# A change to a kernel

A Trainium2 kernel in raw Bass. Each change is traced through the code before it is run; then its result is given, and at the end why.

## The inputs

From the reference program:

~~~python
D_MODEL = 1024
BATCH = 1
SEQ = 512
DEPTH = 1
CHUNK = 64
Q_BLOCK = 128
N_MEM = 256
HEAD_DIM = 64
A_HEADS = 4
A_QK_DIM = HEAD_DIM
A_V_DIM = 2 * HEAD_DIM
B_HEADS = 8
B_DIM = HEAD_DIM
B_LEFT_CHUNKS = 8
B_BAND = B_LEFT_CHUNKS + 1
REL_CLIP = 128
C_HEADS = 4
C_DIM = 128
D_FF = 2816
ROPE_THETA = 10000.0
EPS = 1e-6
NEG = -1e30
N_BRANCH = 3
A_Q = A_HEADS * 2 * A_QK_DIM
A_V = A_HEADS * A_V_DIM
B_W = B_HEADS * B_DIM
C_W = C_HEADS * C_DIM
BRANCH_W = 512
IN_COLS = 2 * A_Q + A_V + 3 * B_W + C_W
_first_inputs = first_inputs
_narrow_inputs = first_inputs
MEM_LEN = 256
NSA_HEADS = 16
NSA_KV_GROUPS = 4
NSA_HPG = NSA_HEADS // NSA_KV_GROUPS
CMP_LEN = 32
CMP_STRIDE = 16
CMP_HIDDEN = 256
SEL_BLOCK = 64
SEL_TOPK = 8
WINDOW = 512
ROPE_THETA_2 = 500000.0
ROPE_DIM = HEAD_DIM // 4
RNN_WIDTH = D_MODEL
RNN_BLOCKS = 16
RNN_BLOCK_DIM = RNN_WIDTH // RNN_BLOCKS
CONV_WIDTH = 4
RGLRU_C = 8.0
XATTN_HEADS = 4
XATTN_WIDTH = XATTN_HEADS * HEAD_DIM
D_FF_2 = 4 * D_MODEL
def setup_inputs(seed=0):
    out = dict(first_inputs(seed))
    for name, value in second_inputs(seed + 1).items():
        if name != "x":
            out[name + "_2"] = value
    return out
def setup_inputs(seed=0):
    import zlib
    import numpy as np
    out = dict(_drawn_inputs(seed))
    spreads = {}
    factors = {'mem_2': 8.0,
     'g_mix_2': 8.0,
     'w_in_2': 8.0,
     'cmp_pos_k_2': 8.0,
     'cmp_pos_v_2': 64.0,
     'w_cmp_k1_2': 8.0,
     'w_cmp_k2_2': 8.0,
     'w_cmp_v1_2': 8.0,
     'w_cmp_v2_2': 8.0,
     'conv_w_2': 64.0,
     'conv_b_2': 64.0,
     'w_rg_a_2': 64.0,
     'b_rg_a_2': 64.0,
     'w_rg_i_2': 64.0,
     'b_rg_i_2': 64.0,
     'rg_lambda_2': 64.0,
     'g_mem_2': 8.0,
     'w_mem_kv_2': 8.0,
     'w_xo_2': 8.0,
     'w_o_2': 8.0,
     'g_mlp_2': 64.0,
     'g_final_2': 8.062,
     'w_up_2': 6.456,
     'w_down_2': 5.896}
    for name, (base, spread) in spreads.items():
        noise = np.random.default_rng([zlib.crc32(name.encode()), seed]).standard_normal(out[name].shape)
        drawn = base * np.exp(spread * noise) if base else spread * noise
        out[name] = __import__('jax').numpy.asarray(drawn.astype(out[name].dtype))
    for name, factor in factors.items():
        out[name] = (out[name] * factor).astype(out[name].dtype)
    return out
~~~

## The kernel

This version passes the check below. Parts that the changes do not touch are left out, as marked.

~~~python
import math
from contextlib import ExitStack
import numpy as np
import concourse.bass as bass
from concourse import mybir
F32 = mybir.dt.float32
F32R = mybir.dt.float32r
ACT = mybir.ActivationFunctionType
ALU = mybir.AluOpType
AX = mybir.AxisListType
P = 128
T = 512
TT = T // P
D = 1024
DC = D // P
# ... lines 16 to 26 left out
VEC_COLS = {}
# ... lines 28 to 34 left out
):
    VEC_COLS[_name] = (_at, _n)
    _at += _n
NVEC = _at
CST_COLS = {}
_at = 0
for _name, _n in (
    ("ident", 128), ("mask_chunk", 512), ("mask_causal", 512), ("mask_cmp", 128), ("valid", 4),
# ... lines 43 to 48 left out
def shape_constants():
# ... lines 50 to 52 left out
        at, n = CST_COLS[name]
        out[: a.shape[0], at:at + n] = a.reshape(a.shape[0], n)
    put("ident", np.eye(P, dtype=f))
# ... lines 56 to 81 left out
def build(nc, a, out, stop=None):
    ctx = ExitStack()
    with ctx:
        sem = lambda name: ctx.enter_context(nc.semaphore(name))
        top = [16512]
        peak = [0]
        def place(name, shape, dt=F32, at=None):
            size = 4
            for n in shape[1:]:
                size *= n
            off = top[0] if at is None else at
            t = nc.alloc_sbuf_tensor_at(name, shape, dt, offset=off)
            if at is None:
                top[0] += (size + 31) // 32 * 32
                peak[0] = max(peak[0], top[0])
                assert top[0] <= 229344, (name, top[0])
            return t
        xT_at = top[0]
        xT = place("xT", [P, DC, T])
# ... lines 101 to 106 left out
        vec = place("vec", [P, NVEC])
        ones = place("ones", [P, P])
# ... lines 109 to 113 left out
        st = place("st", [P, 96])
        nst = place("nst", [P, 3, TT, 8])
        eps = place("eps", [P, 1])
# ... lines 117 to 122 left out
        sqb = [place(f"sqb{s}", [P, T]) for s in range(2)]
        acc = place("acc", [P, T])
        htmp = [place(f"htmp{s}", [P, T]) for s in range(2)]
        diag = place("diag", [P, TT, P])
# ... lines 127 to 130 left out
        bias = place("bias", [P, T], at=S_at + 8192)
# ... lines 132 to 136 left out
        def V(name, c=0, n=1):
            at, _ = VEC_COLS[name]
            return vec[:, at + c:at + c + n]
        ident = C("ident")
        memx = [place(f"memx{m}", [P, MT, D]) for m in range(2)]
        mH = [place(f"mH{m}", [P, DC, MEM], F32R) for m in range(2)]
        mL = [place(f"mL{m}", [P, DC, MEM], F32R) for m in range(2)]
        tkM = place("tkM", [P, MT, 512])
        xin = place("xin", [P, TT, D], at=top[0])
        assert top[0] + 16384 <= 229344
        top[0] = arena
        gH = place("gH", [P, 16, T], F32R)
# ... lines 149 to 154 stand in the diff
        QZ = [place(f"QZ{s}", [P, T]) for s in range(4)]
        bias2 = [bias, place("bias1", [P, T])]
        bias_raw = place("bias_raw", [P, 2, T], at=arena + 8 * 2048)
        PT_at = top[0]
        PT = [place(f"PT{s}", [P, TT, T]) for s in range(2)]
# ... lines 160 to 214 left out
        ps = [ctx.enter_context(nc.psum_tensor(f"ps{b}", [P, T], F32)) for b in range(8)]
        cst_in, x_in, mem_in = sem("cst_in"), sem("x_in"), sem("mem_in")
        w_raw = [sem(f"w_raw{s}") for s in range(2)]
        w_hi = [sem(f"w_hi{s}") for s in range(2)]
        w_lo = [sem(f"w_lo{s}") for s in range(2)]
        slot0_used = sem("slot0_used")
        mm_full = [sem(f"mm_full{b}") for b in range(8)]
        mm_free = [sem(f"mm_free{b}") for b in range(8)]
        pool_cst = sem("pool_cst")
        dve_step, act_step = sem("dve_step"), sem("act_step")
        sq_ready, sq_used = sem("sq_ready"), sem("sq_used")
        stat_full, sd_ready, diag_ready, rr_full = sem("stat_full"), sem("sd_ready"), sem("diag_ready"), sem("rr_full")
        h_tmp, h_hi, h_lo = sem("h_tmp"), sem("h_hi"), sem("h_lo")
        g_hi, g_lo, g_prod = sem("g_hi"), sem("g_lo"), sem("g_prod")
        tok_sq, tok_red, tok_sd, tok_ready = sem("tok_sq"), sem("tok_red"), sem("tok_sd"), sem("tok_ready")
        turn_full, turn_free = sem("turn_full"), sem("turn_free")
        def rows(w):
            return w.rearrange("(c p) n -> p c n", p=P)
        def cols_of(w, base, step, n=256):
            return lambda i: rows(w)[:, :, bass.ds(i * step + base, n)]
# ... lines 235 to 244 left out
        def tok_stage(name, its, w, c0, step=512):
            src = [lambda i, h=h: rows(w)[:, 4 * h:4 * h + 4, bass.ds(i * step + c0, 512)] for h in range(2)]
# ... lines 247 to 250 left out
        def down_stage(name, its, w, r0, nk):
            src = [lambda i, s=s: rows(w)[:, r0:r0 + nk, bass.ds(i * 256 + 128 * s, 128)] for s in range(2)]
            stage(name, its, src, [(nk, 128)] * 2, (0, 2), [0, 2])
        def ffn_stages(n, wg, wu, wd):
            for half, (c0, its, nk) in enumerate(((0, 6, 12), (1536, 5, 10))):
# ... lines 256 to 262 left out
        for n, name in enumerate(("aq", "ak", "av", "bq", "bk", "bv", "cq")):
# ... lines 264 to 286 left out
        def loop(eng, n, body):
# ... lines 288 to 290 left out
            else:
                with eng.Fori(0, n) as i:
# ... lines 293 to 297 left out
        NORMS = ("ffn1", "mix", "ffn2", "final", "g_mix", "g_mlp", "g_final")
        NORM = {n: j for j, n in enumerate(NORMS)}
        HSET = {n: j for j, n in enumerate(("ffn1", "mix", "y1", "ffn2", "g_mix", "y2", "g_mlp"))}
        GAIN = {"ffn1": "ffn1_norm", "mix": "mix_norm", "ffn2": "ffn2_norm", "final": "final_norm",
                "g_mix": "g_mix", "g_mlp": "g_mlp", "g_final": "g_final"}
        G0, at = {}, 0
# ... lines 304 to 311 left out
        PREP_N = {n: j for j, n in enumerate(("mk", "aq", "ak", "bq", "bk", "cq"))}
        red0, at = {}, 0
# ... lines 314 to 317 left out
        sp_out, spilled, spill_back = sem("sp_out"), sem("spilled"), sem("spill_back")
        cmp_in, rg_in = sem("cmp_in"), sem("rg_in")
        bias_in = [sem(f"bias_in{h}") for h in range(2)]
        z_in = [sem(f"z_in{m}") for m in range(2)]
        xt_ready, x_turned, mem_norm_ready, mem_lo, mem_turned, mem_hi, mem_sd, mem_sq = (sem(x) for x in (
            "xt_ready", "x_turned", "mem_norm_ready", "mem_lo", "mem_turned", "mem_hi", "mem_sd", "mem_sq"))
        o_hi, o_lo, ox_hi, ox_lo, out_copied, out_turned = (sem(x) for x in ("o_hi", "o_lo", "ox_hi", "ox_lo", "out_copied", "out_turned"))
        cmp_rb, cmp_h, cmp_hid, cmp_o, cmp_copied, cmp_rope, cmp_turn = (sem(x) for x in (
            "cmp_rb", "cmp_h", "cmp_hid", "cmp_o", "cmp_copied", "cmp_rope", "cmp_turn"))
        xp_ready, xc_ready, rg_full, rg_sig, rg_u = (sem(x) for x in ("xp_ready", "xc_ready", "rg_full", "rg_sig", "rg_u"))
        lam_sum, lam_exp, y_done, y1_done, y2_done, merged = (sem(x) for x in ("lam_sum", "lam_exp", "y_done", "y1_done", "y2_done", "merged"))
        xp_zero, sp_in, sp_exp, sp_ready = (sem(x) for x in ("xp_zero", "sp_in", "sp_exp", "sp_ready"))
        rg_a, rg_t, rg_m2, rg_mult = (sem(x) for x in ("rg_a", "rg_t", "rg_m2", "rg_mult"))
        out_ready, acc_zero, qz_zero, vc_done, wrg_zero = (sem(x) for x in ("out_ready", "acc_zero", "qz_zero", "vc_done", "wrg_zero"))
        attn_at = {}
        atc = [0, 0, 0, 0]
        for n, its, steps, turns, maps, groups in (("A", 2, 16, 8, 2, 2), ("B", 4, 8, 8, 4, 1), ("C", 2, 8, 8, 2, 2),
                                                   ("N0", 2, 36, 36, 18, 2), ("N1", 2, 36, 36, 18, 2),
                                                   ("X", 2, 8, 8, 4, 1)):
            staged0 = attn_at[last]["stage0"] + attn_at[last]["its"] if attn_at else 0
            attn_at[n] = dict(its=its, n=steps, S0=atc[0], T0=atc[1], M0=atc[2], O0=atc[3], turns=turns, maps=maps, groups=groups, stage0=staged0)
            last = n
# ... lines 340 to 346 stand in the diff
        S_RING, T_RING, PV_RING, O_RING = 4, 2, 3, 2
        def load_tile(sp, S, i, s):
            nk, nc_ = S["shp"][s]
            dst = wraw[s][:, 0:nk * nc_].rearrange("p (c n) -> p c n", c=nk)
            sp.dma_start(dst, S["src"][s](i)).then_inc(w_raw[s], 16)
        block = ctx.enter_context(nc.Block())
        @block.sync
        def _(sp):
            sp.dma_start(cst[:, :], a["cst"]).then_inc(cst_in, 16)
            sp.dma_start(vec[:, :], a["vec"]).then_inc(cst_in, 16)
            for m, name in enumerate(("mem", "mem_2")):
# ... lines 358 to 372 left out
        def pool_squares(pool, j, first=False):
            pool.wait_ge(sq_ready, 8 * j + 1)
            pool.memset(acc[:, :], 0.0).then_inc(acc_zero, 1)
            pool.wait_ge(acc_zero, j + 1)
            with pool.Fori(0, DC // 2) as i:
                for s in range(2):
                    pool.wait_ge(sq_ready, i * 2 + (8 * j + s + 1))
                    pool.wait_ge(sq_used, i * 2 + (8 * j + s + 2))
                    pool.tensor_tensor(acc[:, :], acc[:, :], sqb[s][:, :], ALU.add).then_inc(sq_used, 1)
        @block.gpsimd
        def _(pool):
            pool.memset(ones[:, :], 1.0).then_inc(pool_cst, 1)
            pool.memset(eps[:, :], EPS).then_inc(pool_cst, 1)
            pool.memset(kcT[:, :, :], 0.0).then_inc(pool_cst, 1)
            pool.memset(vcp[:, :, :], 0.0).then_inc(pool_cst, 1)
            pool.memset(diag[:, 0, 0:2], 0.0).then_inc(sq_used, 2)
            pool_squares(pool, 0)
            if stop == "mk": return
            pool_squares(pool, 1)
            for z in range(4):
                half = slice(64, 128) if z % 2 == 0 else slice(0, 64)
                pool.wait_ge(sq_used, 2 + 16) if z == 0 else pool.wait_ge(qz_zero, z)
                pool.memset(QZ[z][half, :], 0.0).then_inc(qz_zero, 1)
            if stop in ("aq", "ak", "av", "bq"): return
            for h in range(8 + 2):
                if h >= 2:
# ... lines 399 to 403 left out
                    pool.wait_ge(bias_in[h % 2], 16 * (h // 2))
                    pool.tensor_tensor(b[:, :], bias_raw[:, h % 2, :], C("mask_chunk"), ALU.add).then_inc(bias_ready, 1)
                if h < 8:
                    if h >= 2:
                        pool.wait_ge(bias_ready, h - 1)
# ... lines 409 to 418 stand in the diff
                pool.dma_start(w2c[:, m, :, :], a[f"w_cmp_{n}2_2"][0].rearrange("(c p) n -> p c n", p=P)).then_inc(cmp_in, 16)
            for m in range(2):
                for g in range(4):
                    pool.wait_ge(mm_free[2 * m + g // 2], 1 + stages["kc"]["m0"][2 * m + g // 2] + 1)
                    src = kcv[64 * (g % 2):64 * (g % 2) + 64, 2 * m + g // 2, :]
# ... lines 424 to 429 left out
            for m, n in enumerate("ai"):
# ... lines 431 to 445 left out
            pool.dma_start(xT[:, :, :].rearrange("p c t -> p (c t)"), spill).then_inc(spill_back, 16)
            if stop == "wo2": return
            pool_squares(pool, NORM["g_mlp"])
            pool_squares(pool, NORM["g_final"])
        class Order:
            def __init__(self, eng, sem_):
                self.eng, self.sem, self.n, self.i, self.per = eng, sem_, 0, None, 0
            def __call__(self, ins):
                ins.then_inc(self.sem, 1)
                self.n += 1
                self.eng.wait_ge(self.sem, self.n if self.i is None else self.i * self.per + self.n)
            def loop(self, n, per, body):
# ... lines 458 to 462 left out
                else:
                    at = self.n
                    with self.eng.Fori(0, n) as i:
# ... lines 466 to 491 left out
        def step_of(kind, t):
            if kind == "A":
                return t // 8, t % 2, (t % 8) // 2
            if kind == "N":
                pair, x = t // 18, (t % 18) // 2
                return 2 * pair + t % 2, "c" if x == 0 else "s" if x < 5 else "w", (x - 1) % 4 if x else 0
# ... lines 498 to 592 left out
        def act_attention(act, name, o_to):
# ... lines 594 to 596 left out
            def body(i):
                for slot in range(A["n"] + lag - 1):
                    if slot < A["n"]:
# ... lines 600 to 605 left out
                        else:
# ... lines 607 to 609 left out
                            act.activation(S_of(kind, t)[:, 0:n], S_of(kind, t)[:, 0:n], ACT.Exp, bias=st[:, 8 + t % 4:9 + t % 4],
                                           scale=-1.0, accum_out=st[:, 12 + t % 4:13 + t % 4]).then_inc(s_exp, 1)
# ... lines 612 to 653 left out
        def dve_attention(dve, order, name, stage_in, mask_of, gate_of=None):
            kind = name[0]
            A = attn_at[name]
            def body(i):
                stage_in(i)
                for slot in range(A["n"] + 1):
                    if slot < A["n"]:
# ... lines 661 to 665 left out
                        if m == "c":
                            order(dve.tensor_tensor(s_[:, 0:n], ps[4 + t % 4][:, 0:n], C("mask_cmp"), ALU.add))
                            v = s_[:, 0:n].rearrange("p (q k) -> p q k", q=TT)
                            order(dve.tensor_reduce(st[:, 32:36], v, AX.X, ALU.max))
                            dve.tensor_tensor(v, v, st[:, 32:36].unsqueeze(2).broadcast_to([P, TT, NC32]), ALU.subtract).then_inc(s_masked, 1)
                        else:
                            if kind == "B" and qt == 0:
                                dve.wait_ge(bias_ready, i * 2 + (h + 1))
                            dve.sem_inc(s_taken, 1)
                            neg_max = st[:, 8 + t % 4:9 + t % 4]
                            scored = dve.tensor_tensor_reduce(s_[:, 0:n], ps[4 + t % 4][:, 0:n], mask_of(t, n), -1.0,
                                                              0.0 if m == "w" and qt < TT - 1 else 3e38, ALU.add, ALU.min, neg_max)
                            if m == "w" and qt == TT - 1:
                                order(scored)
                                order(dve.tensor_scalar(st[:, 52 + t % 4:53 + t % 4], neg_max, 0.0, None, ALU.min))
# ... lines 681 to 683 left out
                    if t >= 0:
# ... lines 685 to 689 left out
                        if m == "c":
                            v = s_[:, 0:n].rearrange("p (q k) -> p q k", q=TT)
                            order(dve.tensor_reduce(st[:, 36:40], v, AX.X, ALU.add))
                            order(dve.reciprocal(st[:, 40:44], st[:, 36:40]))
                            order(dve.tensor_tensor(st[:, 44:48], st[:, 40:44], gate_of(i, h, m, None), ALU.mult))
                            dve.tensor_tensor(v, v, st[:, 44:48].unsqueeze(2).broadcast_to([P, TT, NC32]), ALU.mult).then_inc(s_norm, 1)
                        else:
                            if m == "w":
                                order(dve.scalar_tensor_tensor(st[:, 12 + c:13 + c], st[:, 48 + c:49 + c], C("pads")[:, qt:qt + 1],
                                                               st[:, 12 + c:13 + c], ALU.mult, ALU.add))
                            order(dve.reciprocal(st[:, 16 + c:17 + c], st[:, 12 + c:13 + c]))
                            if kind == "A" and m == 1:
                                order(dve.tensor_tensor(st[:, 16 + c:17 + c], st[:, 16 + c:17 + c], gs[:, 3:4], ALU.mult))
                                dve.scalar_tensor_tensor(s_[:, 0:n], s_[:, 0:n], st[:, 16 + c:17 + c], S_of(kind, t - 1)[:, 0:n],
                                                         ALU.mult, ALU.add).then_inc(s_norm, 1)
                            elif kind == "N":
                                dve.tensor_scalar(s_[:, 0:n], s_[:, 0:n], st[:, 16 + c:17 + c], gate_of(i, h, m, qt),
                                                  ALU.mult, ALU.mult).then_inc(s_norm, 1)
                            else:
                                dve.tensor_scalar(s_[:, 0:n], s_[:, 0:n], st[:, 16 + c:17 + c], None, ALU.mult).then_inc(s_norm, 1)
# ... lines 710 to 720 left out
        def pe_cols(pe, S, banks, rh, rl, ready, n=T, fresh=False):
            def body(i, chunks_outside=False):
                for s in range(2):
# ... lines 724 to 729 left out
                    if chunks_outside and s == 0:
                        for b in banks[s]:
                            pe.wait_ge(mm_free[b], free_before(S, b, i))
                        for kc in range(nk):
                            ready(pe, s, kc)
                            for g, b in enumerate(banks[s]):
# ... lines 736 to 739 left out
                    for g, b in enumerate(banks[s]):
# ... lines 741 to 746 left out
            if fresh:
# ... lines 748 to 751 left out
                else:
                    with pe.Fori(1, S["its"]) as i:
# ... lines 754 to 756 left out
        def pe_toks(pe, S, i, lh, ll, ready, tiles=TT, fresh=False):
            for s in range(2):
                pe.wait_ge(w_lo[s], i + (S["k0"] + 1))
                outside = fresh and s == 0
                for n in range(4 * tiles):
# ... lines 762 to 767 left out
                    a_, b_ = lh[:, kc, t * P:(t + 1) * P], ll[:, kc, t * P:(t + 1) * P]
                    wh, wl = whi[s][:, k * 512:(k + 1) * 512], wlo[s][:, k * 512:(k + 1) * 512]
                    mm = mm3(pe, ps[t][:, :], a_, b_, wh, wl, kc == 0, kc == 7)
# ... lines 771 to 774 left out
        def pe_norm(pe, name):
            j = NORM[name]
            pe.wait_ge(sq_used, 2 + 8 * (j + 1))
            for q in range(TT):
                mm = pe.matmul(ps[4][:, q:q + 1], acc[:, q * P:(q + 1) * P], ones[:, 0:1], start=True, stop=True)
# ... lines 780 to 785 stand in the diff
                pe.wait_ge(mm_free[1], free_after(stages["m2"], 1, 0))
            elif name == "oa":
                pe.wait_ge(oa_ready, 4)
            else:
                pe.wait_ge(tok_ready, t0 + tiles)
            for c in range(nchunks):
                if c0 + c >= 4:
                    pe.wait_ge(turn_free, c0 + c - 3)
                for t in range(tiles):
                    mm = pe.transpose(ps[4 + (c0 + c) % 4][:, t * P:(t + 1) * P], cols(t, c), ident)
                mm.then_inc(turn_full, 1)
        def hset_ready(name):
            j = HSET[name]
            def ready(pe, s, kc):
                if s == 0 or kc >= 4:
                    pe.wait_ge(h_lo, 8 * j + kc + 1)
# ... lines 802 to 821 left out
        def pv_a(i, m, src, ob):
            for q in range(TT):
                for kc in range(q + 1):
                    mm = nc.tensor.matmul(ob[:, q * P:(q + 1) * P], src[:, kc, q * P:(q + 1) * P],
                                          Vt[:, kc, bass.ds((i * 2 + m) * P, P)], start=kc == 0, stop=kc == q)
# ... lines 827 to 852 left out
        def pe_compress(pe):
# ... lines 854 to 869 left out
            for aa in range(2):
                mm = pe.transpose(ps[6][:, 256 + aa * NC32:256 + aa * NC32 + NCMP],
                                  kct[:, 2 * aa:2 * aa + 2, :].rearrange("p g d -> p (g d)"), ident[0:NCMP, 0:NCMP])
# ... lines 873 to 882 left out
        def _(pe):
            pe.wait_ge(cst_in, 32)
            pe.wait_ge(x_in, 32)
            for c in range(DC):
                if c >= 2:
                    pe.wait_ge(xt_ready, c - 1)
                for t in range(TT):
                    mm = pe.transpose(ps[6 + c % 2][:, t * P:(t + 1) * P], xin[:, t, c * P:(c + 1) * P], ident)
                mm.then_inc(x_turned, 1)
            for m in range(2):
                pe.wait_ge(mem_norm_ready, m + 1)
                for c in range(0, DC, 2):
# ... lines 895 to 897 left out
                    for d in range(2):
                        for t in range(MT):
                            mm = pe.transpose(ps[n % 4][:, (2 * d + t) * P:(2 * d + t + 1) * P],
                                              memx[m][:, t, (c + d) * P:(c + d + 1) * P], ident)
# ... lines 902 to 914 left out
            pe_norm(pe, "ffn1")
            if stop == "up10": return
            pe_ffn(pe, 1, "ffn1")
            pe_norm(pe, "mix")
# ... lines 919 to 946 left out
                        pe_.wait_ge(o_lo, 4 * n + kc + 1)
                pe_cols(pe, stages[f"gate{n}"], QUAD,
                        lambda i, s, kc, n=n: hH[:, kc, :] if s == 0 else oH[n % 2][:, kc, :],
                        lambda i, s, kc, n=n: hL[:, kc, :] if s == 0 else oL[n % 2][:, kc, :], ready)
            pe_cols(pe, stages["wo"], QUAD, hh, hl, hset_ready("y1"), fresh=True)
# ... lines 952 to 959 stand in the diff
            pe_compress(pe)
            if stop == "xr": return
            pe_cols(pe, stages["xr"], QUAD, hh, hl, no_wait)
            pe_rg(pe)
# ... lines 964 to 989 left out
            for t in range(TT):
                mm = pe.transpose(ps[3][:, t * 48:(t + 1) * 48], ngT[:, t * P:(t + 1) * P], ident[0:48, 0:48])
# ... lines 992 to 1015 left out
            pe_norm(pe, "g_mlp")
# ... lines 1017 to 1019 left out
            pe_norm(pe, "g_final")
            for c in range(DC):
                pe.wait_ge(h_tmp, 8 * 6 + c + 1)
                if c >= 2:
                    pe.wait_ge(out_copied, c - 1)
                for t in range(TT):
                    mm = pe.transpose(ps[6 + c % 2][:, t * P:(t + 1) * P], htmp[c % 2][:, t * P:(t + 1) * P], ident)
                mm.then_inc(out_turned, 1)
        def act_norm_scale(act, name):
            j = NORM[name]
            act.wait_ge(stat_full, j + 1)
            act.activation(st[:, 0:4], ps[4][:, 0:4], ACT.Sqrt, bias=eps[:, 0:1], scale=1.0 / D).then_inc(sd_ready, 1)
        def act_hset(act, name, src_ready, src):
            j = HSET[name]
            for c in range(DC):
                src_ready(c)
                act.activation(hH[:, c, :], src(c), ACT.Copy).then_inc(h_hi, 1)
        def act_norm(act, name):
            act_norm_scale(act, name)
            j = NORM[name]
            act_hset(act, name, lambda c: act.wait_ge(h_tmp, 8 * j + c + 1), lambda c: htmp[c % 2][:, :])
        def act_sq(act, j, c, i=0):
            act.wait_ge(sq_used, i * 2 + (8 * j + c + 1))
            act.activation(sqb[c % 2][:, :], xT[:, i * 2 + c, :], ACT.Square).then_inc(sq_ready, 1)
        def act_ffn_up(act, n, half):
            S = stages[f"up{n}{half}"]
            g0 = G0[f"{n}{half}"]
            def body(i):
# ... lines 1048 to 1050 left out
                    act.activation(act_t[g][:, :], ps[g][:, :], ACT.Silu).then_inc(mm_free[g], 1)
                act_split(act, S, 0, i)
                for g in range(2):
                    act.wait_ge(mm_free[2 + g], free_after(S, 2 + g, i))
                    act.activation(gH[:, i * 2 + g, :], prod[g][:, :], ACT.Copy).then_inc(g_hi, 1)
# ... lines 1056 to 1067 stand in the diff
                body(S["its"] - 1)
            else:
                loop(act, S["its"], body)
        def act_quad(act, name, evac, after=None):
            S = stages[name]
# ... lines 1073 to 1081 left out
        def act_tok_norm(act, name, tiles, heads, tkb):
# ... lines 1083 to 1085 left out
            act.wait_ge(sq_used, 2 + 8 * (1 if name == "mk" else NORM["mix"] + 1))
            for t in range(tiles):
# ... lines 1088 to 1090 left out
                act.activation(sqb[t % 2][:, :], ps[t][:, :], ACT.Square).then_inc(tok_sq, 1)
# ... lines 1092 to 1094 left out
            for t in range(tiles):
                act.wait_ge(tok_red, r0 + t + 1)
                act.activation(nst[:, 1, t, 0:heads], nst[:, 0, t, 0:heads],
                               ACT.Sqrt, bias=eps[:, 0:1], scale=heads / 512.0).then_inc(tok_sd, 1)
            if name == "cq":
                act_split(act, S, 1, 0)
        def act_turned(act, name, n, dst, scale=1.0, w=T):
            _, c0 = PREP[name]
            for c in range(n):
                act.wait_ge(turn_full, c0 + c + 1)
                act.activation(dst(c), ps[4 + (c0 + c) % 4][:, 0:w], ACT.Copy, scale=scale).then_inc(turn_free, 1)
# ... lines 1106 to 1112 left out
        def _(act):
# ... lines 1114 to 1117 left out
            for m in range(2):
                for t in range(MT):
                    order(act.activation(prod_junk[:, 0:D], memx[m][:, t, :], ACT.Square, accum_out=st[:, 64 + 2 * m + t:65 + 2 * m + t]))
                act.activation(st[:, 68 + 2 * m:70 + 2 * m], st[:, 64 + 2 * m:66 + 2 * m], ACT.Sqrt, bias=eps[:, 0:1], scale=1.0 / D).then_inc(mem_sd, 1)
            for c in range(DC):
                act.wait_ge(xt_ready, c + 1)
                act_sq(act, 0, c)
# ... lines 1125 to 1127 left out
            for m in range(2):
                for c in range(DC):
                    n = 4 * m + c // 2
                    act.wait_ge(mem_turned, n + 1)
                    act.activation(mH[m][:, c, :], ps[n % 4][:, (c % 2) * MEM:(c % 2 + 1) * MEM], ACT.Copy,
                                   scale=V("mem_norm" if m == 0 else "g_mem", c)).then_inc(mem_hi, 1)
# ... lines 1134 to 1138 left out
            act_turned(act, "mk", 4, lambda c: mkT[:, c, :], V("c_k"), MEM)
# ... lines 1140 to 1147 left out
            act_norm(act, "ffn1")
            if stop == "up10": return
            for half in range(2):
                act_ffn_up(act, 1, half)
                act_down(act, f"dn1{half}", NORM["mix"] if half else None)
            act.wait_ge(lam_sum, 1)
            act.activation(lamw[:, 2:4], lamw[:, 0:2], ACT.Exp).then_inc(lam_exp, 1)
            act_norm(act, "mix")
            if stop == "aq": return
            for n, name in enumerate(("aq", "ak")):
# ... lines 1158 to 1167 left out
            act.activation(oas[:, 1, :, :], oas[:, 0, :, :], ACT.Sqrt, bias=eps[:, 0:1], scale=1.0 / P).then_inc(oa_sd, 1)
            for n, name in enumerate(("bq", "bk")):
# ... lines 1170 to 1177 left out
            act_turned(act, "bk", 4, lambda c: KT[:, c, :], V("b_k"))
# ... lines 1179 to 1193 left out
            for n in range(3):
                S = stages[f"gate{n}"]
                def body(i, S=S, n=n):
                    for g in range(2):
                        act.wait_ge(mm_full[g], full(S, g, i))
                        act.wait_ge(mm_free[2 + g], free_before(S, 2 + g, i))
                        act.activation(sg[g][:, :], ps[g][:, :], ACT.Sigmoid,
                                       bias=vec[:, bass.ds(i * 2 + (VEC_COLS["b_gate"][0] + 8 * n + g), 1)]).then_inc(mm_free[g], 1)
# ... lines 1202 to 1206 left out
            j = HSET["y1"]
            def y_ready(c):
                act.wait_ge(y_done, c + 1)
            act_hset(act, "y1", y_ready, lambda c: y[:, c, :])
            def resid_evac(name, j):
                S = stages[name]
                def evac(i, b):
                    act.wait_ge(mm_free[b], free_after(S, b, i))
                    act.wait_ge(sq_used, 8 * j + 4 * i + b + 1)
                    act.activation(sqb[b % 2][:, :], xT[:, 4 * i + b, :], ACT.Square).then_inc(sq_ready, 1)
                return evac
            act_quad(act, "wo", resid_evac("wo", NORM["ffn2"]))
            if stop == "up20": return
            act_norm(act, "ffn2")
            for half in range(2):
# ... lines 1222 to 1231 stand in the diff
            act_quad(act, "gr", lambda i, b: act.activation(gg[:, 4 * i + b, :], ps[b][:, :], ACT.Gelu_apprx_tanh).then_inc(mm_free[b], 1))
            for m in range(2):
                for hc in range(2):
                    act.wait_ge(cmp_h, 2 * m + hc + 1)
# ... lines 1236 to 1254 left out
            act.activation(sp8[:, 1, :], sp8[:, 0, :], ACT.Exp, scale=-1.0).then_inc(sp_exp, 1)
            for c in range(DC):
                for m, (t, n) in enumerate(((rg, "b_rg_a"), (gi, "b_rg_i"))):
                    act.wait_ge(rg_full, 2 * c + m + 1)
                    act.activation(t[:, c, :], ps[4 + 2 * (c % 2) + m][:, :], ACT.Sigmoid, bias=V(n, c)).then_inc(rg_sig, 1)
            act.wait_ge(sp_ready, 1)
            act.wait_ge(rg_sig, 16)
            for c in range(DC):
                act.activation(av[:, c, :], rg[:, c, :], ACT.Exp, scale=sp8[:, 6, c:c + 1]).then_inc(rg_a, 1)
                act.wait_ge(rg_a, c + 1)
                act.activation(rg[:, c, :], rg[:, c, :], ACT.Tanh, scale=sp8[:, 7, c:c + 1]).then_inc(rg_t, 1)
# ... lines 1266 to 1273 left out
            for c in range(DC):
                act.wait_ge(rg_m2, c + 1)
                act.activation(rg[:, c, :], rg[:, c, :], ACT.Sqrt).then_inc(rg_mult, 1)
# ... lines 1277 to 1284 left out
            for n, name in enumerate(("ksv", "kwv")):
# ... lines 1286 to 1295 left out
            for g in range(2):
                act.wait_ge(mm_full[g], full(S, g, 0))
                act.activation(qx[:, g, :], ps[g][:, :], ACT.Copy, scale=0.125).then_inc(mm_free[g], 1)
# ... lines 1299 to 1321 left out
            act_hset(act, "y2", lambda c: act.wait_ge(y2_done, c + 1), lambda c: yacc[:, c, :])
            if stop == "wo2": return
            act.wait_ge(spill_back, 16)
            act_quad(act, "wo2", resid_evac("wo2", NORM["g_mlp"]))
            act_norm(act, "g_mlp")
            for half in range(2):
# ... lines 1328 to 1343 left out
                act_down(act, f"md{half}", NORM["g_final"] if half else None)
# ... lines 1345 to 1348 left out
        def dve_norm_scale(dve, order, name):
            j = NORM[name]
            dve.wait_ge(sd_ready, j + 1)
            order(dve.reciprocal(st[:, 4:8], st[:, 0:4]))
            dve.tensor_tensor(diag[:, :, :], ident.unsqueeze(1).broadcast_to([P, TT, P]),
                              st[:, 4:8].unsqueeze(2).broadcast_to([P, TT, P]), ALU.mult).then_inc(diag_ready, 1)
            dve.wait_ge(rr_full, j + 1)
        def dve_lo(dve, j, c, src):
            dve.wait_ge(h_hi, 8 * j + c + 1)
# ... lines 1358 to 1363 stand in the diff
                    if c >= 2:
                        dve.wait_ge(h_lo, 8 * j + c - 1)
                    dve.scalar_tensor_tensor(htmp[c % 2][:, :], xT[:, c, :], V(GAIN[name], c), ps[5][:, :],
                                             ALU.mult, ALU.mult).then_inc(h_tmp, 1)
                if c:
                    dve_lo(dve, j, c - 1, htmp[(c - 1) % 2][:, :])
# ... lines 1370 to 1383 left out
        def dve_down(dve, key, scale):
            S = stages[key]
            def body(i):
                for s in range(2):
                    dve.wait_ge(mm_full[2 * s], full(S, 2 * s, i))
                    x_ = xT[:, i * 2 + s, :]
                    dve.scalar_tensor_tensor(x_, ps[2 * s][:, :], scale, x_, ALU.mult, ALU.add).then_inc(mm_free[2 * s], 1)
# ... lines 1391 to 1405 left out
        def dve_tok_norm(dve, order, name, tiles, heads, tkb, rope=None):
# ... lines 1407 to 1410 left out
            for t in range(tiles):
                dve.wait_ge(tok_sq, r0 + t + 1)
                dve.tensor_reduce(nst[:, 0, t, 0:heads], sqb[t % 2][:, :].rearrange("p (h d) -> p h d", h=heads), AX.X, ALU.add).then_inc(tok_red, 1)
            if name != "cq":
                dve_split(dve, S, 1, 0)
            for t in range(tiles):
                dve.wait_ge(tok_sd, r0 + t + 1)
                order(dve.reciprocal(nst[:, 2, t, 0:heads], nst[:, 1, t, 0:heads]))
                dve.wait_ge(mm_free[t], free_after(S, t, 0))
                v = tkb[:, t, :].rearrange("p (h d) -> p h d", h=heads)
                r = nst[:, 2, t, 0:heads].unsqueeze(2).broadcast_to([P, heads, d])
                if rope is None:
                    dve.tensor_tensor(v, v, r, ALU.mult).then_inc(tok_ready, 1)
                else:
                    order(dve.tensor_tensor(v, v, r, ALU.mult))
                    c_ = rtab[:, rope, t, :].unsqueeze(1).broadcast_to([P, heads, HD])
                    s_ = rtab[:, rope + 1, t, :].unsqueeze(1).broadcast_to([P, heads, HD])
# ... lines 1428 to 1432 left out
                    dve.tensor_tensor(v, t1, t2, ALU.add).then_inc(tok_ready, 1)
            if name == "cq":
                dve_split(dve, S, 1, 0)
        def dve_tok_rope(dve, order, name, stage_name, i):
            S = stages[stage_name]
            for t in range(TT):
# ... lines 1439 to 1441 left out
                c_ = C("cosN")[:, 8 * t:8 * t + 8].unsqueeze(1).broadcast_to([P, 8, 8])
                s_ = C("sinN")[:, 8 * t:8 * t + 8].unsqueeze(1).broadcast_to([P, 8, 8])
                for n, (x_, f_) in enumerate(((x1, c_), (x2, s_), (x2, c_), (x1, s_))):
# ... lines 1445 to 1447 left out
                dve.tensor_tensor(x2, rn[2][:, :, :], rn[3][:, :, :], ALU.add).then_inc(tok_ready, 1)
# ... lines 1449 to 1452 left out
        def _(dve):
            order = Order(dve, dve_step)
            for b in range(8):
                dve.memset(st[:, 80 + b:81 + b], 0.0).then_inc(mm_free[b], 1)
            dve.memset(st[:, 88:89], 0.0).then_inc(t_free, T_RING)
            dve.memset(st[:, 89:90], 0.0).then_inc(pv_done, PV_RING)
            dve.memset(st[:, 90:91], 0.0).then_inc(o_free, O_RING)
            dve.memset(st[:, 91:92], 0.0).then_inc(g_prod, 2)
            dve.wait_ge(cst_in, 32)
# ... lines 1462 to 1467 stand in the diff
            dve.tensor_reduce(lamw[:, 1:2], V("lam", 128, 64), AX.X, ALU.add).then_inc(lam_sum, 1)
            for m in range(2):
                dve.wait_ge(mem_sd, m + 1)
                order(dve.reciprocal(st[:, 72 + 2 * m:74 + 2 * m], st[:, 68 + 2 * m:70 + 2 * m]))
                for t in range(MT):
                    ins = dve.tensor_scalar(memx[m][:, t, :], memx[m][:, t, :], st[:, 72 + 2 * m + t:73 + 2 * m + t], None, ALU.mult)
                ins.then_inc(mem_norm_ready, 1)
            for c in range(DC):
                dve.wait_ge(x_turned, c + 1)
                dve.tensor_copy(xT[:, c, :], ps[6 + c % 2][:, :]).then_inc(xt_ready, 1)
# ... lines 1478 to 1480 left out
            for m in range(2):
                for c in range(DC):
                    n = 4 * m + c // 2
                    dve.wait_ge(mem_hi, 2 * n + 2)
                    dve.scalar_tensor_tensor(mL[m][:, c, :], ps[n % 4][:, (c % 2) * MEM:(c % 2 + 1) * MEM],
                                             V("mem_norm" if m == 0 else "g_mem", c), f32(mH[m][:, c, :]),
# ... lines 1487 to 1493 left out
            dve_norm(dve, order, "ffn1")
# ... lines 1495 to 1500 left out
            dve.tensor_scalar(gs[:, 3:4], lamw[:, 4:5], -LAMBDA_INIT, None, ALU.add)
            dve_norm(dve, order, "mix")
            if stop == "aq": return
            cos_, sin_ = (C(n).rearrange("p (q d) -> p q d", q=TT) for n in ("cosA", "sinA"))
            for r, (n, scale) in enumerate((("a_qg", HD ** -0.5), ("a_kg", 1.0))):
                g_ = lambda a_, b_: V(n, a_, b_).unsqueeze(1).broadcast_to([P, TT, b_])
                if scale != 1.0:
                    order(dve.tensor_scalar(V(n, 0, 64), V(n, 0, 64), scale, None, ALU.mult))
# ... lines 1509 to 1511 left out
            for r, name in enumerate(("aq", "ak")):
# ... lines 1513 to 1532 left out
            order(dve.reciprocal(oas[:, 2, :, :], oas[:, 1, :, :]))
            dve.wait_ge(o_free, O_RING + attn_at["B"]["O0"])
            for h in range(4):
                v = oT[:, h, :].rearrange("p (q d) -> p q d", q=TT)
                dve.tensor_tensor(v, v, oas[:, 2, h, :].unsqueeze(2).broadcast_to([P, TT, P]), ALU.mult).then_inc(oa_ready, 1)
# ... lines 1538 to 1543 left out
            def stage_b(i):
# ... lines 1545 to 1548 left out
                dve.tensor_copy(vst[:, :, :], Vt[:, :, bass.ds(i * P, P)]).then_inc(staged, 1)
# ... lines 1550 to 1553 left out
            def stage_c(i):
                dve.wait_ge(pv_done, M_(attn_at["C"], i, 0) + PV_RING)
                for h in range(2):
                    dve.tensor_copy(QZ[h][:, :], QT[:, i * 2 + h, :])
                    ins = dve.tensor_copy(vst[:, 2 * h:2 * h + 2, :], mv[:, :, bass.ds((i * 2 + h) * P, P)])
# ... lines 1559 to 1567 left out
            for n in range(3):
                S = stages[f"gate{n}"]
                def body(i, S=S, n=n):
                    dve_split(dve, S, 0, i)
                    for g in range(2):
# ... lines 1573 to 1577 left out
                        if n:
                            dve.wait_ge(mm_free[2 + g], free_after(S, 2 + g, i))
                            ins = dve.tensor_tensor(yc, yc, gt[g][:, :], ALU.add)
# ... lines 1581 to 1586 left out
            for c in range(DC):
                dve_lo(dve, HSET["y1"], c, y[:, c, :])
            def resid(name):
                S = stages[name]
                def work(i, b):
                    dve.wait_ge(mm_full[b], full(S, b, i))
                    x_ = xT[:, 4 * i + b, :]
                    dve.tensor_tensor(x_, ps[b][:, :], x_, ALU.add).then_inc(mm_free[b], 1)
                return work
            dve_quad(dve, "wo", resid("wo"))
            if stop == "up20": return
            dve_norm(dve, order, "ffn2")
# ... lines 1599 to 1608 stand in the diff
            def blocks(m):
                dve.wait_ge(z_in[m], 16 * 8)
                for k in range(16):
                    if m and not k:
                        dve.wait_ge(cmp_h, 2)
                    dve.tensor_scalar(RB[:, k, :, :], Z[m][:, :, 2 * k:2 * k + 16 * (NCMP - 1) + 1:16],
                                      V("pos_k" if m == 0 else "pos_v", k), None, ALU.add).then_inc(cmp_rb, 1)
# ... lines 1616 to 1619 left out
            c_ = C("cosC")[0:NCMP, :].unsqueeze(1).broadcast_to([NCMP, 4, 8])
            s_ = C("sinC")[0:NCMP, :].unsqueeze(1).broadcast_to([NCMP, 4, 8])
            r_ = [crn[:, n, :, :] for n in range(4)]
            for n, (x_, f_) in enumerate(((x1, c_), (x2, s_), (x2, c_), (x1, s_))):
# ... lines 1624 to 1626 left out
            dve.tensor_tensor(x2, r_[2], r_[3], ALU.add).then_inc(cmp_rope, 1)
# ... lines 1628 to 1632 left out
            order(dve.tensor_scalar(L(5), V("rg_lambda", 0, 8), -1.0, None, ALU.mult))
            dve.tensor_tensor(L(0), L(5), V("rg_lambda", 0, 8), ALU.max).then_inc(sp_in, 1)
            def conv(i, b):
                c = 4 * i + b
                dve.wait_ge(mm_free[b], free_after(stages["xr"], b, i))
                w = lambda k: V("conv_w", 8 * k + c)
                order(dve.tensor_scalar(xc[:, c, :], xp[c % 2][:, 0:T], w(0), V("conv_b", c), ALU.mult, ALU.add))
                for k in range(1, 4):
                    ins = dve.scalar_tensor_tensor(xc[:, c, :], xp[c % 2][:, k:T + k], w(k), xc[:, c, :], ALU.mult, ALU.add)
# ... lines 1642 to 1646 left out
            order(dve.tensor_scalar(L(2), L(1), 2.0, None, ALU.add))
            order(dve.reciprocal(L(3), L(2)))
            order(dve.tensor_tensor(L(2), L(1), L(3), ALU.mult))
            order(dve.tensor_tensor(L(3), L(2), L(2), ALU.mult))
            order(dve.tensor_scalar(L(4), L(3), 1.0 / 17, 1.0 / 15, ALU.mult, ALU.add))
            for k in (13, 11, 9, 7, 5, 3, 1):
                order(dve.tensor_tensor(L(4), L(4), L(3), ALU.mult))
                order(dve.tensor_scalar(L(4), L(4), 1.0 / k, None, ALU.add))
# ... lines 1655 to 1657 left out
            order(dve.tensor_tensor(L(4), L(4), L(5), ALU.add))
# ... lines 1659 to 1663 left out
            for c in range(DC):
                dve.wait_ge(rg_t, c + 1)
                order(dve.tensor_tensor(rt2[c % 2][:, :], av[:, c, :], av[:, c, :], ALU.mult))
                dve.scalar_tensor_tensor(rg[:, c, :], rt2[c % 2][:, :], 1.0, rg[:, c, :], ALU.add, ALU.mult).then_inc(rg_m2, 1)
# ... lines 1668 to 1673 left out
            for c in range(DC):
                dve.wait_ge(rg_mult, c + 1)
                order(dve.tensor_tensor(gi[:, c, :], gi[:, c, :], rg[:, c, :], ALU.mult))
                order(dve.tensor_tensor_scan(rg[:, c, :], av[:, c, :], gi[:, c, :], 0.0, ALU.mult, ALU.add))
# ... lines 1678 to 1688 left out
            order(dve.tensor_tensor(ng[:, :, 0:48:3], ng[:, :, 0:48:3], C("valid").unsqueeze(2).broadcast_to([P, TT, 16]), ALU.mult))
# ... lines 1690 to 1712 left out
            def merge(S, used, src, last):
                def work(i, b):
# ... lines 1715 to 1718 left out
                    ins = dve.tensor_tensor(yacc[:, c, :], yacc[:, c, :], src[:, c, :], ALU.add)
# ... lines 1720 to 1753 left out
            for c in range(DC):
                if c >= 2:
                    dve.wait_ge(out_turned, c - 1)
                dve.scalar_tensor_tensor(htmp[c % 2][:, :], xT[:, c, :], V("g_final", c), ps[5][:, :], ALU.mult, ALU.mult).then_inc(h_tmp, 1)
# ... lines 1758 to 1760 left out
def lay_out(inputs):
    arrays = {n: np.ascontiguousarray(inputs[n]) for n in _INS}
    vec = np.zeros((P, NVEC), np.float32)
    def put(name, a):
        at, n = VEC_COLS[name]
# ... lines 1766 to 1783 left out
    at = np.clip(np.arange(P)[:, None] + T - P - np.arange(T)[None, :], -P, P) + P
# ... lines 1785 to 1798 left out
~~~

## The check

Each version is built for the chip and then run in the instruction-level simulator with its race detector on. The run must end, and the outputs must be finite and agree with the reference within bounds. A version can fail by a data race, a semaphore race, a deadlock, NaN or inf, wrong values, a read of memory that it has not written, or a refusal by the build. The simulator fills memory that was never written with NaN and refuses most reads of bytes that still belong to an earlier tile. The race detector takes semaphore waits and drains, with what follows from them, as order. Queue order serves between TensorE's matmuls and transposes, except in the row-tile case below; on another engine it does not order a compute instruction's write after an earlier compute instruction's read, whatever the distance. It also counts as data races, when nothing orders them, two engines on one PSUM bank and 32-partition quadrant, reads included; two matmuls from different row tiles of one tiling mode into one bank and quadrant; and two Pool instructions in which different Q7 cores both read or both write the same 16 partitions, the cores being counted from each operand's start partition. A wait on an engine's compute instruction covers its earlier compute instructions. Most reads of SBUF or PSUM bytes last written under another tensor's name are refused, padding included.

## Change 1, to the kernel above

~~~diff
--- before.py
+++ after.py
@@ -149,6 +149,7 @@
         gL = place("gL", [P, 16, T], F32R)
         act_t = [place(f"act_t{s}", [P, T]) for s in range(2)]
         prod = [place(f"prod{s}", [P, T]) for s in range(2)]
+        acc_g = place("acc_g", [P, T])
         prod_junk = place("junk", [P, D], at=norm_at + 4096 + 2048)
         top[0] = arena
         oT = place("oT", [P, 12, T])
@@ -340,7 +341,7 @@
             atc = [atc[0] + its * steps, atc[1] + its * turns, atc[2] + its * maps, atc[3] + its * groups]
         s_full, s_taken, s_masked, s_exp, s_norm = (sem(x) for x in ("s_full", "s_taken", "s_masked", "s_exp", "s_norm"))
         t_full, t_free, pv_done, o_free, staged = (sem(x) for x in ("t_full", "t_free", "pv_done", "o_free", "staged"))
-        bias_ready = sem("bias_ready")
+        bias_ready, pair_ready = sem("bias_ready"), sem("pair_ready")
         oa_sq, oa_sd, oa_ready = (sem(x) for x in ("oa_sq", "oa_sd", "oa_ready"))
         for n, per in (("A", 24), ("B", 8), ("C", 8), ("N0", 76), ("N1", 76), ("X", 8)):
             attn_at[n]["order"] = per
@@ -409,10 +410,17 @@
                     pool.dma_start(bias_raw[:, h % 2, :], a["rel"][h]).then_inc(bias_in[h % 2], 16)
             if stop in ("gate0", "wo"): return
             pool_squares(pool, NORM["ffn2"])
-            pool_squares(pool, NORM["final"])
-            pool_squares(pool, NORM["g_mix"])
+            pool.wait_ge(sq_ready, 8 * NORM["final"] + 1)
+            for m, a_ in enumerate((acc, acc_g)):
+                pool.memset(a_[:, :], 0.0).then_inc(acc_zero, 1)
+                pool.wait_ge(acc_zero, NORM["final"] + 1 + m)
+            with pool.Fori(0, DC) as i:
+                for s, a_ in enumerate((acc, acc_g)):
+                    pool.wait_ge(sq_ready, i * 2 + (8 * NORM["final"] + s + 1))
+                    pool.wait_ge(sq_used, i * 2 + (8 * NORM["final"] + s + 2))
+                    pool.tensor_tensor(a_[:, :], a_[:, :], sqb[s][:, :], ALU.add).then_inc(sq_used, 1)
             if stop == "kc": return
-            pool.wait_ge(h_lo, 8 * (HSET["g_mix"] + 1))
+            pool.wait_ge(h_tmp, 8 * (NORM["g_mix"] + 1))
             pool.dma_start(spill, xT[:, :, :].rearrange("p c t -> p (c t)")).then_inc(spilled, 16)
             for m, n in enumerate("kv"):
                 pool.dma_start(w1c[m][:, :, :], a[f"w_cmp_{n}1_2"][0].rearrange("(m p) n -> p m n", p=P)).then_inc(cmp_in, 16)
@@ -780,6 +788,16 @@
             mm.then_inc(stat_full, 1)
             pe.wait_ge(diag_ready, j + 1)
             pe.matmul(ps[5][:, :], ones[:, :], diag[:, :, :].rearrange("p a b -> p (a b)"), start=True, stop=True).then_inc(rr_full, 1)
+        def pe_norm_pair(pe):
+            j = NORM["g_mix"]
+            pe.wait_ge(sq_used, 2 + 8 * (j + 1))
+            for m, a_ in enumerate((acc, acc_g)):
+                for q in range(TT):
+                    mm = pe.matmul(ps[4 + 3 * m][:, q:q + 1], a_[:, q * P:(q + 1) * P], ones[:, 0:1], start=True, stop=True)
+                mm.then_inc(stat_full, 1)
+            for m in range(2):
+                pe.wait_ge(diag_ready, j + m)
+                pe.matmul(ps[5 + m][:, :], ones[:, :], diag[:, :, :].rearrange("p a b -> p (a b)"), start=True, stop=True).then_inc(rr_full, 1)
         def pe_turn(pe, name, cols, nchunks, tiles=TT, src=None):
             t0, c0 = PREP[name]
             if name == "m2":
@@ -952,8 +970,7 @@
             if stop == "up20": return
             pe_norm(pe, "ffn2")
             pe_ffn(pe, 2, "ffn2")
-            pe_norm(pe, "final")
-            pe_norm(pe, "g_mix")
+            pe_norm_pair(pe)
             if stop == "kc": return
             pe_cols(pe, stages["kc"], QUAD, hh, hl, hset_ready("g_mix"), fresh=True)
             pe_cols(pe, stages["gr"], QUAD, hh, hl, no_wait)
@@ -1056,12 +1073,19 @@
                 act_split(act, S, 1, i)
             loop(act, S["its"], body)
         def act_down(act, key, j=None):
+            pair = j == NORM["final"]
             S = stages[key]
             def body(i):
                 for s in range(2):
                     if j is not None:
                         act.wait_ge(mm_free[2 * s], free_after(S, 2 * s, i))
-                        act_sq(act, j, s, i)
+                        if pair:
+                            for m in range(2):
+                                act.wait_ge(sq_used, i * 4 + (8 * j + 2 * s + m + 1))
+                                gain = {"scale": vec[:, bass.ds(i * 2 + (VEC_COLS["final_norm"][0] + s), 1)]} if m else {}
+                                act.activation(sqb[m][:, :], xT[:, i * 2 + s, :], ACT.Square, **gain).then_inc(sq_ready, 1)
+                        else:
+                            act_sq(act, j, s, i)
                     act_split(act, S, s, i)
             if S["name"] == LAST:
                 loop(act, S["its"] - 1, body)
@@ -1222,10 +1246,9 @@
                 act_ffn_up(act, 2, half)
                 act_down(act, f"dn2{half}", NORM["final"] if half else None)
             act_norm_scale(act, "final")
-            for c in range(DC):
-                act.wait_ge(h_tmp, 8 * NORM["final"] + c + 1)
-                act_sq(act, NORM["g_mix"], c)
-            act_norm(act, "g_mix")
+            act.wait_ge(pair_ready, 1)
+            act.activation(st[:, 56:60], st[:, 60:64], ACT.Sqrt, bias=eps[:, 0:1], scale=1.0 / D).then_inc(sd_ready, 1)
+            act_hset(act, "g_mix", lambda c: act.wait_ge(h_tmp, 8 * NORM["final"] + c + 1), lambda c: htmp[c % 2][:, :])
             if stop == "kc": return
             act_quad(act, "kc", lambda i, b: act.activation(kcv[:, b, :], ps[b][:, :], ACT.Copy).then_inc(mm_free[b], 1))
             act.wait_ge(spilled, 16)
@@ -1358,6 +1381,8 @@
             dve.tensor_tensor(hL[:, c, :], src, f32(hH[:, c, :]), ALU.subtract).then_inc(h_lo, 1)
         def dve_norm(dve, order, name):
             dve_norm_scale(dve, order, name)
+            dve_norm_chunks(dve, name)
+        def dve_norm_chunks(dve, name):
             j = HSET[name]
             for c in range(DC + 1):
                 if c < DC:
@@ -1462,6 +1487,7 @@
             dve.tensor_scalar(gs[:, 0:1], V("a_sub"), 1.0 - LAMBDA_INIT, None, ALU.mult)
             dve.tensor_scalar(gs[:, 1:2], V("b_q"), HD ** -0.5, None, ALU.mult)
             dve.tensor_scalar(gs[:, 2:3], V("c_q"), P ** -0.5, None, ALU.mult)
+            dve.tensor_tensor(V("g_mix", 0, 8), V("g_mix", 0, 8), V("final_norm", 0, 8), ALU.mult)
             order(dve.tensor_tensor(V("lam", 0, 64), V("lam", 0, 64), V("lam", 64, 64), ALU.mult))
             order(dve.tensor_tensor(V("lam", 128, 64), V("lam", 128, 64), V("lam", 192, 64), ALU.mult))
             dve.tensor_reduce(lamw[:, 0:1], V("lam", 0, 64), AX.X, ALU.add)
@@ -1599,10 +1625,25 @@
             for half in range(2):
                 dve_ffn_up(dve, 2, half)
                 dve_down(dve, f"dn2{half}", 0.5)
-            dve_norm_scale(dve, order, "final")
+            j = NORM["final"]
+            dve.wait_ge(sd_ready, j + 1)
+            order(dve.reciprocal(st[:, 4:8], st[:, 0:4]))
+            dve.wait_ge(stat_full, j + 2)
+            order(dve.tensor_tensor(st[:, 60:64], ps[7][:, 0:4], st[:, 4:8], ALU.mult))
+            dve.tensor_tensor(st[:, 60:64], st[:, 60:64], st[:, 4:8], ALU.mult).then_inc(pair_ready, 1)
+            dve.wait_ge(sd_ready, j + 2)
+            order(dve.reciprocal(st[:, 76:80], st[:, 56:60]))
+            order(dve.tensor_tensor(st[:, 76:80], st[:, 76:80], st[:, 4:8], ALU.mult))
+            for m, at in enumerate((76, 4)):
+                if m:
+                    dve.wait_ge(rr_full, j + 1)
+                dve.tensor_tensor(diag[:, :, :], ident.unsqueeze(1).broadcast_to([P, TT, P]),
+                                  st[:, at:at + 4].unsqueeze(2).broadcast_to([P, TT, P]), ALU.mult).then_inc(diag_ready, 1)
+            dve_norm_chunks(dve, "g_mix")
+            dve.wait_ge(rr_full, j + 2)
+            dve.wait_ge(h_lo, 8 * (HSET["g_mix"] + 1))
             for c in range(DC):
-                dve.scalar_tensor_tensor(xT[:, c, :], xT[:, c, :], V("final_norm", c), ps[5][:, :], ALU.mult, ALU.mult).then_inc(h_tmp, 1)
-            dve_norm(dve, order, "g_mix")
+                dve.scalar_tensor_tensor(xT[:, c, :], xT[:, c, :], V("final_norm", c), ps[6][:, :], ALU.mult, ALU.mult).then_inc(h_tmp, 1)
             if stop == "kc": return
             for s in range(2):
                 dve_split(dve, stages["kc"], s, 0)
~~~

### Trace

1. The hunks in order.
- SBUF: `acc_g` [P,512], 2048 B, in the arena after `prod`.
- Semaphore `pair_ready`.
- Pool: two `pool_squares` become one 8-trip loop over `acc` and `acc_g`. The spill waits on `h_tmp` instead of `h_lo`.
- PE: `pe_norm_pair` writes ps[4], ps[7], ps[5] and ps[6], and touches `stat_full`, `diag_ready` and `rr_full`.
- PE call site replaced.
- `act_down`: two squares per chunk, the second scaled by `final_norm`.
- ACT: second Sqrt from st 60:64 into 56:60, then `act_hset`.
- DVE: `dve_norm_chunks` split out.
- DVE: gain product into V("g_mix").
- DVE: scale chain in st 4:8, 60:64 and 76:80, two diags, chunks, then the xT update from ps[6].

2. Space. gH and gL take 65536 B, and act_t and prod 8192 B, so `acc_g` covers arena+73728 to arena+75776. The total cannot be formed because the start of the arena is left out. Is `acc_g` written before it is read? `pool.memset(a_[:, :], 0.0)` covers all of it under that name. The printed overlays oT (24576 B), QZ, bias1 and PT end at arena+51200, so they do not meet it. Arena tensors in lines 160 to 214 are not printed, so a value living through ffn2 in those bytes cannot be excluded.

3. Do earlier users of those bytes finish before the memset? Pool waits `sq_ready` >= 25. The ACT square that raises it follows `mm_free` from the DVE of dn21, which follows PE. Earlier compute of the three engines is covered. The printed Pool DMAs that load weights into the arena come after `h_tmp` >= 40, which follows PE's read of `acc_g` through `stat_full`. Closed for printed accesses.

4. Squares. NORM final = 3 and g_mix = 4. ACT index k = 4i+2s+m, with wait `sq_used` >= 24+k+1. Pool index k = 2i+s, with waits `sq_ready` >= 24+k+1 and `sq_used` >= 24+k+2. The seed is 2.
- First trip: k=0 on ACT needs 25 and 26 stands; Pool needs `sq_ready` 25 and `sq_used` 26, and leaves 27.
- Middle: k=7 on ACT (i=1, s=1, m=1) needs 32, meaning square 5 has been consumed, the last user of sqb[1]. Pool at i=3, s=1 needs 32 and 33.
- Last: k=15 on ACT needs 40. Pool needs 40 and 41, and leaves 42.

PE waits 2+8*5 = 42. Parity matches, since sqb[m] and sqb[s] both go by k%2. Even k goes to `acc` (x squared), odd k to `acc_g` (gained).

5. `acc_zero`: three earlier norms leave 3. The memsets wait 4 and 5, and g_mlp (j=5) waits 6. Each add sees the memset and its predecessor complete by explicit waits. All Pool operands of the new code start at partition 0 with full height, so their core shares coincide. Can the `acc` memset overtake PE's ffn2 read? `stat_full`, then ACT, DVE, the ffn2 work and `sq_ready` 25 order it.

6. The scaled Square takes `vec[:, bass.ds(i * 2 + (VEC_COLS["final_norm"][0] + s), 1)]`, a [P,1] fp32 pointer. The Trainium skill's ScalarE page allows per-partition scale, applied before the function, so the result is (g·x)². The chunk index i*2+s matches xT. For dn11 j is 1, and for the first halves None, so `pair` is false there. The final_norm columns are not modified anywhere printed.

7. PSUM. PE puts sums in ps[4] with `stat_full` 4 and in ps[7] with `stat_full` 5. ACT reads ps[4] after 4 while PE writes ps[7], another bank. DVE reads ps[7] after `dve.wait_ge(stat_full, j + 2)` = 5. Each instruction has one PSUM input. Could an old reader of ps[6] or ps[7] be open? Their reads precede the `sq_used` 42 chain, which passes through both engines.

8. Scale chain. `sd_ready` 4 gives reciprocal r1 in st 4:8, ordered. st 60:64 = ps[7]*r1, ordered, then *r1, raising `pair_ready` to 1. ACT waits 1, writes st 56:60 and raises `sd_ready` to 5. DVE waits 5, forms r2 in 76:80, ordered, then *r1, ordered. Columns: mem statistics use 64 to 75, the seeds 80 to 91, the window minimum 52 to 55. Printed uses of 56:64 and 76:80 are only the new ones. ACT cannot block here: `pair_ready` needs `sd_ready` 4, which ACT's first Sqrt raises before this wait, and `stat_full` 5, which PE raises before it waits on any diag.

9. Diags. The first (at=76) raises `diag_ready` to 4. PE with j=4, m=0 waits 4, writes ps[5] and raises `rr_full` to 4. DVE waits `rr_full` 4 before overwriting diag, which closes the write-after-read. The second raises 5, PE waits 5, writes ps[6] and gives `rr_full` 5. PE's ps[6] write beside DVE's ps[5] reads is on different banks. The next norm expects 6 for `diag_ready`, `rr_full`, `sd_ready` and `stat_full`; all stand at 5 beforehand.

10. Chunks. HSET g_mix = 4. `h_tmp` stands at 24 after ffn2, so chunks raise 25 to 32. ACT waits 8*3+c+1: c=0 needs 25, c=4 needs 29, c=7 needs 32. `h_hi` and `h_lo` run 33 to 40, as `dve_lo` and `hset_ready` expect. Reuse of htmp: at c=2 DVE waits `h_lo` 33, the lo of chunk 0, which itself followed ACT's read. The lag loop runs to DC, so `h_lo` reaches 40.

11. The late xT update is a same-engine write after read. Queue order would not serve, but `dve.wait_ge(h_lo, 8 * (HSET["g_mix"] + 1))` = 40 covers every chunk read, and ACT's squares precede `sd_ready`. The updates raise `h_tmp` 33 to 40. Pool's spill waits 8*5 = 40, the last update, so the DMA reads finished xT. Because DVE passed `h_lo` 40 first, the old protection is also kept. g_mlp waits from 41 and PE's output stage from 49, both consistent.

12. Does PE reuse ps[6] in `pe_compress` before DVE has read it? DVE issues the kc `dve_split` after the updates, and in the printed token form PE waits `w_lo` before its stage. The `pe_cols` wait is in a left-out line, but this `dve_split` makes the weights of the gr stage, and PE issues the gr matmuls, which need them, before `pe_compress`.

13. Values. With r1 = rsqrt(mean x² + eps), the normalised stream is x·r1·gf. Its mean square is r1²·sum((gf·x)²)/D, which `scale=1.0 / D` and eps then complete. The chunk is x·(gm·gf)·(r1·r2). The product `dve.tensor_tensor(V("g_mix", 0, 8), ...)` follows `cst_in` 32 and precedes the read by many DVE waits. xT gets x·gf·r1 from ps[6]. This is algebraically equal; only rounding moves.

14. Weighing. No printed line yields a fault. The riskiest access is the late in-place xT write with the moved spill, closed by `h_lo` 40 and `h_tmp` 40. What remains is the unseen layout under `acc_g` and rounding. The forecast is a pass.

Verdict before the run: it passes the check (chance of passing: 86 in 100).

### Result

The version passed the check.

## Why change 1 passed

A near version failed with a data race:

~~~text
PsumBankConflict: PSUM bank conflict (core 0): Activation READ(ps4) and the earlier PE WRITE(ps4) both use PSUM bank 4, partitions 0-31, and nothing orders them: the earlier instruction is PE instruction #5595 and engine Activation is only synchronized with PE instructions through #5591.
Prior Instruction I-4087 :  PE Matmult out=[dt.float32@ps4_set+7:[[512, 128], [1, 1]]] in=[dt.float32@ones_60_set:[[128, 128], [1, 1]], dt.float32@acc_g_101_set+384:[[512, 128], [1, 128]]] start_tensor_calc=True stop_tensor_calc=True tile_size=(128, 128) tile_position=(0, 0)  update:S[stat_full]++1
[cut]
~~~

From that version to this one:

~~~diff
--- before.py
+++ after.py
@@ -794,5 +794,5 @@
             for m, a_ in enumerate((acc, acc_g)):
                 for q in range(TT):
-                    mm = pe.matmul(ps[4][:, 4 * m + q:4 * m + q + 1], a_[:, q * P:(q + 1) * P], ones[:, 0:1], start=True, stop=True)
+                    mm = pe.matmul(ps[4 + 3 * m][:, q:q + 1], a_[:, q * P:(q + 1) * P], ones[:, 0:1], start=True, stop=True)
                 mm.then_inc(stat_full, 1)
             for m in range(2):
@@ -1247,5 +1247,4 @@
                 act_down(act, f"dn2{half}", NORM["final"] if half else None)
             act_norm_scale(act, "final")
-            act.wait_ge(stat_full, NORM["g_mix"] + 1)
             act.wait_ge(pair_ready, 1)
             act.activation(st[:, 56:60], st[:, 60:64], ACT.Sqrt, bias=eps[:, 0:1], scale=1.0 / D).then_inc(sd_ready, 1)
@@ -1631,5 +1630,5 @@
             order(dve.reciprocal(st[:, 4:8], st[:, 0:4]))
             dve.wait_ge(stat_full, j + 2)
-            order(dve.tensor_tensor(st[:, 60:64], ps[4][:, 4:8], st[:, 4:8], ALU.mult))
+            order(dve.tensor_tensor(st[:, 60:64], ps[7][:, 0:4], st[:, 4:8], ALU.mult))
             dve.tensor_tensor(st[:, 60:64], st[:, 60:64], st[:, 4:8], ALU.mult).then_inc(pair_ready, 1)
             dve.wait_ge(sd_ready, j + 2)
~~~

The easiest place to break was the pair of statistics. ACT's first Sqrt reads `ps[4][:, 0:4]` as soon as `stat_full` reaches 4, and PE raises that after the four `acc` matmuls, while the four `acc_g` matmuls are still to come. `ps[4 + 3 * m][:, q:q + 1]` sends those to ps[7], so the read and the later writes never share a bank. DVE reads ps[7] only after `dve.wait_ge(stat_full, j + 2)`, which is 5.

The near version wrote them to `ps[4][:, 4 * m + q:4 * m + q + 1]`. Its message names a PE write at `ps4_set+7` from `acc_g_101_set+384`, which is m=1, q=3, instruction #5595. Activation was synchronized only through #5591, four matmuls earlier, the last `acc` one. The likely reader is the Sqrt in `act_norm_scale(act, "final")`. The extra `act.wait_ge(stat_full, NORM["g_mix"] + 1)` stood after that read and could not protect it. It was also redundant, since `pair_ready` follows DVE's wait for 5, and this version drops it.

The rule is in the check and in the Trainium skill's PSUM page: two engines on one bank and quadrant collide even at disjoint columns.

The in-place xT update is held by `dve.wait_ge(h_lo, 8 * (HSET["g_mix"] + 1))`, 40; its removal was not run.

On a chip. No chip run of this version is shown, and a pass in the simulator leaves that open.

The trace in hindsight. Step 7 decided it: ACT may read ps[4] at `stat_full` 4 because the second sums go to ps[7], the separation the near version lacked. Recounting gives the same `sq_used` 42, `stat_full` and `diag_ready` 5, `h_lo` 40 and arena+75776. 

Step 14 ranked the late xT write above the bank choice; both are closed. Step 2's unseen arena layout, step 7's earlier readers of ps[6] and ps[7], and step 12's `w_lo` wait rested partly on left-out lines. The pass settles those for the checker, and settles the rounding doubt of step 13 for the tested inputs.

To carry over. When two reductions are issued back to back and another engine may read the first at its own semaphore count, check that the second writes a different PSUM bank, or that the wait for its last write stands before the first read. Disjoint columns of one bank are not enough.
